# A change to a kernel

A Trainium2 kernel in raw Bass. Each change is traced through the code before it is run; then its result is given, and at the end why.

## The inputs

From the reference program:

~~~python
D_MODEL = 1024
BATCH = 1
SEQ = 1024
DEPTH = 2
CHUNK = 64
N_MIXERS = 2
POOL_WINDOWS = (2, 4, 8, 16)
N_POOL_GROUPS = len(POOL_WINDOWS)
POOL_GROUP = D_MODEL // N_POOL_GROUPS
N_HEADS = 8
HEAD_DIM = D_MODEL // N_HEADS
CONV_WIDTH = 4
D_FF = 4 * D_MODEL
RMS_EPS = 1e-6
PROJ_WIDTH = 4 * D_MODEL + 2 * N_HEADS
N_POOL_LAYERS = (DEPTH + 1) // 2
N_MLSTM_LAYERS = DEPTH // 2
kernel_name = "hybrid_pool_mlstm_sandwich_trunk"
_drawn_inputs = setup_inputs
def setup_inputs(seed: int = 0) -> dict:
    key = jax.random.key(seed)
    ks = jax.random.split(key, 20)
    nrm = jax.random.normal
    f32 = jnp.float32
    x = nrm(ks[0], (BATCH, SEQ, D_MODEL), f32)
    mix_pre_g = 1.0 + 0.02 * nrm(ks[1], (DEPTH, D_MODEL), f32)
    mix_post_g = 1.0 + 0.02 * nrm(ks[2], (DEPTH, D_MODEL), f32)
    ffn_pre_g = 1.0 + 0.02 * nrm(ks[3], (DEPTH, D_MODEL), f32)
    ffn_post_g = 1.0 + 0.02 * nrm(ks[4], (DEPTH, D_MODEL), f32)
    pool_w = nrm(ks[5], (N_POOL_LAYERS, N_POOL_GROUPS, POOL_GROUP, POOL_GROUP), f32) * POOL_GROUP ** -0.5
    pool_b = 0.02 * nrm(ks[6], (N_POOL_LAYERS, D_MODEL), f32)
    pool_scale = 1.0 + 0.1 * nrm(ks[7], (N_POOL_LAYERS, D_MODEL), f32)
    mlstm_w_in = nrm(ks[8], (N_MLSTM_LAYERS, D_MODEL, PROJ_WIDTH), f32) * D_MODEL ** -0.5
    mlstm_conv_w = nrm(ks[9], (N_MLSTM_LAYERS, CONV_WIDTH, 2 * D_MODEL), f32) * CONV_WIDTH ** -0.5
    mlstm_conv_b = 0.02 * nrm(ks[10], (N_MLSTM_LAYERS, 2 * D_MODEL), f32)
    mlstm_i_bias = 0.1 * nrm(ks[11], (N_MLSTM_LAYERS, N_HEADS), f32)
    mlstm_f_bias = (jnp.linspace(3.0, 6.0, N_HEADS, dtype=f32)[None, :]
                    + 0.1 * nrm(ks[12], (N_MLSTM_LAYERS, N_HEADS), f32))
    mlstm_head_norm_w = 1.0 + 0.02 * nrm(ks[13], (N_MLSTM_LAYERS, D_MODEL), f32)
    mlstm_w_out = nrm(ks[14], (N_MLSTM_LAYERS, D_MODEL, D_MODEL), f32) * D_MODEL ** -0.5
    mlp_w1 = nrm(ks[15], (DEPTH, D_MODEL, D_FF), f32) * D_MODEL ** -0.5
    mlp_w2 = nrm(ks[16], (DEPTH, D_FF, D_MODEL), f32) * D_FF ** -0.5
    return {"x": x, "mix_pre_g": mix_pre_g, "mix_post_g": mix_post_g,
            "ffn_pre_g": ffn_pre_g, "ffn_post_g": ffn_post_g,
            "pool_w": pool_w, "pool_b": pool_b, "pool_scale": pool_scale,
            "mlstm_w_in": mlstm_w_in, "mlstm_conv_w": mlstm_conv_w, "mlstm_conv_b": mlstm_conv_b,
            "mlstm_i_bias": mlstm_i_bias, "mlstm_f_bias": mlstm_f_bias,
            "mlstm_head_norm_w": mlstm_head_norm_w, "mlstm_w_out": mlstm_w_out,
            "mlp_w1": mlp_w1, "mlp_w2": mlp_w2}
def setup_inputs(seed=0):
    import zlib
    import numpy as np
    out = dict(_drawn_inputs(seed))
    spreads = {}
    factors = {'mix_post_g': 2.89,
     'ffn_pre_g': 9.132,
     'ffn_post_g': 8.855,
     'mlstm_conv_b': 8.0,
     'mlstm_i_bias': 64.0,
     'mlstm_head_norm_w': 26.815}
    for name, (base, spread) in spreads.items():
        noise = np.random.default_rng([zlib.crc32(name.encode()), seed]).standard_normal(out[name].shape)
        drawn = base * np.exp(spread * noise) if base else spread * noise
        out[name] = __import__('jax').numpy.asarray(drawn.astype(out[name].dtype))
    for name, factor in factors.items():
        out[name] = (out[name] * factor).astype(out[name].dtype)
    return out
~~~

## The kernel

This version passes the check below. Parts that the changes do not touch are left out, as marked.

~~~python
from contextlib import ExitStack
import numpy as np
import concourse.bass as bass
from concourse import mybir
ALU = mybir.AluOpType
ACT = mybir.ActivationFunctionType
F32 = mybir.dt.float32
F32R = mybir.dt.float32r
RADD = bass.bass_isa.ReduceOp.add
P = 128
D = 1024
SEQ = 1024
HALVES = 2
T = SEQ // HALVES
KT = D // P
D_FF = 4 * D
HEADS = 8
HEAD_DIM = D // HEADS
TAPS = 4
LC = 128
# ... lines 21 to 23 left out
HALO = 16
# ... lines 25 to 34 left out
PLAIN = 8
PAIRS = (F_TILES - PLAIN) // 2
# ... lines 37 to 45 left out
BANKS = 4
STEPS = HALVES * HEADS
A11, A12, A21, A22, S1, S2, S3, S4 = range(8)
PRODUCTS = ("P1", "P5", "P6", "P2", "P7", "P3", "P4")
# ... lines 50 to 56 stand in the diff
LAST_D = (4, 5, 6, 7, 0, 1, 2, 3)
FRONT = 3 * PLAIN
H_RING = 3
EARLY = 3
AHEAD = 4
# ... lines 62 to 67 stand in the diff
V_HEAD_NORM, V_GATE_B = 160, 168
VECS = 169
C_IDENT, C_MASK = 0, P
CONSTS = P + T
NW = len(WINDOWS)
B_SELF, B_NEXT, B_FIRST = 0, NW * P, NW * (P + HALO)
# ... lines 74 to 77 left out
def step_of(n):
    if n < NP * PAIRS:
        return SECOND_ORDER[n // PAIRS], n % PAIRS
    return "N1", n - NP * PAIRS
def plan():
    p = {"block": {}, "dram": [], "unit": [], "group": {}, "evac": [], "count": [],
         "row": [], "width": [], "end": [], "plain": {}, "pair": {}, "step": {}}
# ... lines 85 to 110 left out
        for half in range(HALVES):
# ... lines 112 to 163 left out
class OwnSteps:
    def __init__(self, engine, sem):
        self.engine, self.sem, self.n = engine, sem, 0
    def begin(self, ins):
        self.n += 1
        ins.then_inc(self.sem, 1)
# ... lines 170 to 174 left out
def build(nc, x_in, x_tokens, weights, w_first, w_second, vecs_in, consts_in, bands_in, out):
# ... lines 176 to 179 left out
    PLAIN_DONE, PAIR, STEP = plan_["plain"], plan_["pair"], plan_["step"]
# ... lines 181 to 183 left out
    with ExitStack() as ctx:
        def sb(name, shape, dt=F32):
            return ctx.enter_context(nc.sbuf_tensor(name, shape, dt))
        def psum(name, shape):
            return ctx.enter_context(nc.psum_tensor(name, shape, F32))
        def sem(name):
            return ctx.enter_context(nc.semaphore(name))
# ... lines 191 to 212 left out
        with ExitStack() as arena:
            def sb1(name, shape, dt=F32):
                return arena.enter_context(nc.sbuf_tensor(name, shape, dt))
# ... lines 216 to 220 left out
            with ExitStack() as top:
                for q in ("t1", "t3", "t2"):
                    XQ_HI[q] = top.enter_context(nc.sbuf_tensor(f"x{q}_hi", [P, 4, T], F32R))
                    XQ_LO[q] = top.enter_context(nc.sbuf_tensor(f"x{q}_lo", [P, 4, T], F32R))
                raw_odd = top.enter_context(nc.sbuf_tensor("raw_odd", [P, 2 * BLK], F32))
                sums = top.enter_context(nc.sbuf_tensor("sums", [P, 4, T], F32))
            with ExitStack() as front:
                hp_hi = front.enter_context(nc.sbuf_tensor("hp_hi", [P, PLAIN, T], F32R))
                hp_lo = front.enter_context(nc.sbuf_tensor("hp_lo", [P, PLAIN, T], F32R))
                y_part = front.enter_context(nc.sbuf_tensor("y_part", [P, KT, T], F32))
# ... lines 231 to 253 left out
            m_run = sb1("m_run", [HEADS, STEPS])
        with ExitStack() as arena:
            w2 = {}
            for q in (A11, A21, A22, A12):
# ... lines 258 to 265 stand in the diff
            x_last = arena.enter_context(nc.sbuf_tensor("x_last", [P, KT, T], F32))
        def XH(half, k):
            return XQ_HI[f"{k // 4 + 1}{half + 1}"][:, k % 4, :]
        def XL(half, k):
# ... lines 270 to 292 left out
        bank = [psum(f"bank{i}", [P, T]) for i in range(BANKS)]
        core = [psum(f"core{i}", [P, T]) for i in range(4)]
        eight = bank + core
# ... lines 296 to 317 left out
        lo_ready = sem("w_lo_ready")
# ... lines 319 to 348 left out
        w2_landed = {q: [sem(f"w2_landed{q}_{c}") for c in range(W2_CHUNKS)] for q in (A11, A21, A22, A12)}
# ... lines 350 to 355 left out
        w2_sums = sem("second_weight_sums_ready")
# ... lines 357 to 359 left out
        bank_done = sem("second_bank_done")
        y_copied = sem("y_copied")
        y_added = sem("y_added")
# ... lines 363 to 399 left out
        block = ctx.enter_context(nc.Block())
# ... lines 401 to 410 left out
        CHAIN = {key: n for n, (key, *_) in enumerate(CHAINS)}
        LAST_GROUP = {("pool", 1): ("pool", 1, 7), ("lstm", 0): ("out", 1, 7), ("lstm", 1): ("out", 3, 7)}
        NORM_POST = (0, 2, 4, 6, 8, 10, 12, 13)
        NORM_PRE = (1, 3, 5, 7, 9, 11)
# ... lines 415 to 422 stand in the diff
            return "pool", chain - 1
        def evacuated(eng, key):
            who, count = EVAC[GROUPS[key]]
# ... lines 426 to 428 left out
        def plain_bank(layer, m):
            q = (POOL_GROUPS if layer == 0 else POOL_GROUPS + LSTM_GROUPS) + m
            return bank[q % BANKS]
        def plain_of_bank(layer, b, half):
            return max(m for m in range((half + 1) * PLAIN) if plain_bank(layer, m) is bank[b])
        def second_bank(d):
# ... lines 435 to 449 stand in the diff
        def bank_complete(eng, layer, kind, at, of):
            products = list(SECOND_ORDER)
            before = layer * (2 * (KT - 1) + NP * 3)
            if kind != "N0":
                before += KT - 1 + 3 * (NP if kind == "N1" else products.index(kind))
            if at < of - 1:
                eng.wait_ge(bank_done, before + at + 1)
            elif kind == "N0":
                eng.wait_ge(group_done, PLAIN_DONE[layer, 2 * PLAIN - 1])
            else:
                n = STEPS2 - 1 if kind == "N1" else (products.index(kind) + 1) * PAIRS - 1
# ... lines 461 to 467 stand in the diff
            "residual": {2: (0,), 3: (1, 2), 4: (3,), 5: (4, 5), 6: (6,), 7: (7,)},
            "square": {3: (0, 1), 4: (2,), 5: (3, 4), 6: (5, 6), 7: (7,)},
            "add": {4: (0, 1), 5: (2,), 6: (3, 4), 7: (5, 6), 8: (7,)},
# ... lines 471 to 476 left out
        def lstm_slots(b):
            return {
                "post_square": {b: (0, 1), b + 1: (2, 3), b + 2: (4, 5), b + 3: (6, 7)},
                "post_add": {b + 1: (0, 1), b + 2: (2, 3), b + 3: (4, 5), b + 4: (6, 7)},
# ... lines 481 to 483 left out
                "add": {b + 10 + i: ks for i, ks in enumerate(SIX)},
                "root_pre": {b + 17: 1}, "recip_pre": {b + 18: 1},
                "normed": {b + 19 + i: (2 * i, 2 * i + 1) for i in range(4)},
                "high": {b + 20 + i: (2 * i, 2 * i + 1) for i in range(4)},
                "low": {b + 21 + i: (2 * i, 2 * i + 1) for i in range(4)},
# ... lines 489 to 497 stand in the diff
                         P3_AT + 6: (4,), P3_AT + 7: (5,), P3_AT + 9: (6,), P3_AT + 10: (7,)},
            "square": {P3_AT + 1: (0,), P3_AT + 2: (1,), P3_AT + 4: (2,), P3_AT + 5: (3,),
                       P3_AT + 7: (4,), P3_AT + 8: (5,), P3_AT + 10: (6,), P3_AT + 11: (7,)},
            "add": {P3_AT + 2: (0,), P3_AT + 3: (1,), P3_AT + 5: (2,), P3_AT + 6: (3,),
                    P3_AT + 8: (4,), P3_AT + 9: (5,), P3_AT + 11: (6,), N1_AT: (7,)},
            "root_pre": {N1_AT + 2: 1}, "recip_pre": {N1_AT + 2: 1},
            "normed": {N1_AT + 2: (0,), N1_AT + 3: (1, 2), N1_AT + 4: (3, 4), N1_AT + 5: (5, 6), N1_AT + 6: (7,)},
            "high": {N1_AT + 3: (0, 1), N1_AT + 4: (2, 3), N1_AT + 5: (4, 5), N1_AT + 6: (6,), N1_AT + 7: (7,)},
            "low": {N1_AT + 4: (0, 1), N1_AT + 5: (2, 3), N1_AT + 6: (4, 5), N1_AT + 7: (6, 7)},
        }
        @block.sync
        def _(sp):
            def split_done(u):
                sp.wait_ge(hi_ready, u + 1)
                sp.wait_ge(lo_ready, u + 1)
# ... lines 513 to 519 left out
            def pair_load(layer, i):
                if i == 1:
                    split_done(UNIT[BLOCK["first", layer, 1, PLAIN - 1]])
                elif i >= 2:
                    split_done(PAIR[layer, i - 2, "P4"][0])
# ... lines 525 to 534 left out
            def hidden_load(layer, n):
# ... lines 536 to 540 left out
                src = h_plain_dram[k] if kind == "N1" else h_pair_dram[k, :, H_ROW[kind], :]
                sp.dma_start(h_raw[:, at % H_RAW, :], src).then_inc(h_landed[at % H_RAW], 16)
            def second_weights(layer, q, c):
                s = slice(c * W2_PER, (c + 1) * W2_PER)
                sp.dma_start(w2[q][:, s, :], w_second[layer, q, :, s, :]).then_inc(w2_landed[q][c], 16)
            def mlp(layer):
# ... lines 547 to 554 left out
                split_done(PAIR[layer, PAIRS - 2, "P4"][0])
                sp.dma_start(raw_odd[:, :].rearrange("p (i t) -> p i t", i=AHEAD),
                             w_second[layer, A11, :, 0:AHEAD, :]).then_inc(early_landed, 16)
                pairs_stored(layer, H_RAW - 1)
                for n in range(H_RAW):
# ... lines 560 to 571 stand in the diff
                    if n == PAIRS - 2 - H_RAW:
                        pairs_stored(layer, PAIRS - 1)
                        sp.wait_ge(part_stored, 16 * (layer + 1))
                        sp.dma_start(y[0][:, :, :], y_part_dram).then_inc(part_landed, 16)
                    if n + H_RAW < STEPS2:
# ... lines 577 to 584 stand in the diff
                    if 0 <= m < PLAIN:
                        load(BLOCK["second", layer, 1, m])
            loads(0, POOL_BLOCKS)
            mlp(0)
# ... lines 589 to 591 left out
            sp.wait_ge(y_added, ADDS + ADD_END["P5"])
            sp.dma_start(x_last[:, :, :], x_scratch[1].rearrange("k p t -> p k t")).then_inc(x_last_landed, 16)
        @block.tensor
        def _(pe):
            def split_ready(n):
                pe.wait_ge(hi_ready, UNIT[n] + 1)
                pe.wait_ge(lo_ready, UNIT[n] + 1)
# ... lines 599 to 605 left out
            def sum_squares(n, tiles=range(KT), o=None, order=tuple(range(KT))):
                for k in tiles:
                    at = KT * FOREGROUND.index(n) + order.index(k)
                    pe.wait_ge(sq_ready, at + 1)
                    nc.tensor.matmul((o or core[3])[:, :], ones[:, :], (end_sq[:, k, :] if n == NORMS - 1 else squares[k]),
                                     start=(k == order[0]), stop=(k == order[-1])).then_inc(sq_summed, 1)
            def three_passes(g, row, cols_of, hi, lo, tiles, before=None, after=None):
                n, o = len(tiles), bank[g % BANKS][:, :]
# ... lines 614 to 675 left out
            def plain_first(layer, half):
# ... lines 677 to 679 left out
                for f in range(PLAIN):
# ... lines 681 to 685 left out
                    elif half:
                        pe.wait_ge(part_copied, layer * KT + bank.index(plain_bank(layer, m)) + 1)
# ... lines 688 to 704 left out
            def plain_second(layer):
                for k in range(PLAIN):
# ... lines 707 to 710 left out
                    for d in ds:
# ... lines 712 to 720 left out
                        ins = nc.tensor.matmul(o, b, hp_hi[:, k, :], start=False, stop=(k == PLAIN - 1), skip_group_check=True)
                        if d == ds[-1]:
                            ins.then_inc(group_done, 1)
                        elif k == PLAIN - 1:
                            ins.then_inc(bank_done, 1)
            def pairs_first(layer):
                for i in range(PAIRS):
                    n = layer * PAIRS + i
                    x, yb, z = pair_banks(i)
                    for name in PRODUCTS:
                        u, _ = PAIR[layer, i, name]
                        if i == 0 and name in ("P5", "P6", "P7", "P4"):
                            pe.wait_ge(t_ready, 4 * layer + {"P5": 1, "P7": 2, "P6": 3, "P4": 4}[name])
# ... lines 734 to 736 left out
                        if i == 1 and name == "P1":
                            pe.wait_ge(part_copied, (layer + 1) * KT)
                        if name == "P1" and i >= 2:
                            pe.wait_ge(c21_taken, n - 1)
                        if name == "P5" and i >= 2:
                            pe.wait_ge(c12_added, n - 1)
                        if name == "P2" and i >= 2:
                            pe.wait_ge(c11_added, n - 1)
                        if name == "P6":
                            pe.wait_ge(p1_copied, n + 1)
                        if name == "P3":
                            pe.wait_ge(p5_copied, n + 1)
                        if name == "P7":
                            pe.wait_ge(u2_copied, n + 1)
                        if name == "P4":
                            pe.wait_ge(c22_added, n + 1)
                        pe.wait_ge(hi_ready, u + 1)
                        pe.wait_ge(lo_ready, u + 1)
                        o = {"P1": x, "P6": x, "P7": x, "P4": x, "P5": yb, "P3": yb, "P2": z}[name][:, :]
                        fresh, final = name in ("P1", "P5", "P2"), name in ("P4", "P3", "P2")
                        xh, xl = XQ_HI[RIGHT[name]], XQ_LO[RIGHT[name]]
                        for k in range(4):
                            c = ROW[u] * T + k * P
                            a, b = w_hi[:, c:c + P], w_lo[:, c:c + P]
                            nc.tensor.matmul(o, a, xh[:, k, :], start=(fresh and k == 0), stop=False, skip_group_check=True)
                            nc.tensor.matmul(o, a, xl[:, k, :], start=False, stop=False, skip_group_check=True)
                            last = nc.tensor.matmul(o, b, xh[:, k, :], start=False, stop=(final and k == 3), skip_group_check=True)
                        last.then_inc(group_done, 1)
            def second_free(layer, kind, d):
                copies, adds = COPIES * layer, ADDS * layer
                if kind in ("P1", "P2"):
                    done = (layer + 1) * PAIRS - (kind == "P1")
                    pe.wait_ge(c11_added, done)
# ... lines 770 to 787 stand in the diff
                for n in range(STEPS2):
                    kind, k = step_of(n)
                    plain = kind == "N1"
                    u, _ = STEP[layer, n]
                    at = layer * STEPS2 + n
                    pe.wait_ge(hi_ready, u + 1)
                    pe.wait_ge(lo_ready, u + 1)
# ... lines 795 to 807 stand in the diff
                        nc.tensor.matmul(o[:, :], a, hl, start=False, stop=False, skip_group_check=True)
                        ins = nc.tensor.matmul(o[:, :], b, hh, start=False, stop=(final and last), skip_group_check=True)
                        if d == ds[-1]:
                            ins.then_inc(group_done, 1)
                        elif last:
                            ins.then_inc(bank_done, 1)
# ... lines 814 to 818 left out
            def turn_gates(half):
# ... lines 820 to 822 left out
                for c in range(CPH):
                    last = nc.tensor.transpose(core[3][:, c * P:(c + 1) * P], rows[:, c * LC:(c + 1) * LC], ident)
                last.then_inc(gate_cols, 1)
            def turn(j):
# ... lines 827 to 832 left out
                for c in range(CPH):
                    s = slice(c * LC, (c + 1) * LC)
                    nc.tensor.transpose(core[0][:, s], kT[:, s], ident)
                for c in range(CPH):
                    s = slice(c * LC, (c + 1) * LC)
                    nc.tensor.transpose(core[1][:, s], vT[:, s], ident)
# ... lines 839 to 870 left out
            def lstm():
                pe.wait_ge(vecs_in_s, 32)
                for j in range(STEPS + 1):
# ... lines 874 to 877 left out
                    if j < STEPS and j % HEADS == 0:
                        pe.wait_ge(hn_ready, CHAIN["mlp0", half] + 1)
                        if j == 0:
                            pe.wait_ge(y_added, ADD_END["P3"] + 1)
                        project(("gate", half), BLOCK["gate", half], half)
                    for t, work in enumerate((turn, updates, numerators, turn_back)):
                        if j == 0 and t < BANKS - 1:
                            pe.wait_ge(y_added, ADD_END["P3"] + t + 2)
                        if j == 0 and t == BANKS - 1:
                            pe.wait_ge(y_added, ADDS)
# ... lines 888 to 923 left out
            pe.wait_ge(y_added, 2 * ADDS)
# ... lines 925 to 942 left out
        def add_residual(eng, steps, chain, beside=None):
            (_, half), post, _, _ = CHAINS[chain]
            eng.wait_ge(rstd_ready, NORM_POST[chain] + 1)
            for k in range(KT):
# ... lines 947 to 958 left out
                eng.tensor_tensor(y[half][:, k, :], old, step_t[:, :], ALU.add).then_inc(xnew_ready, 1)
# ... lines 960 to 986 left out
        def _(act):
# ... lines 988 to 997 left out
            def root(n):
                src = tot
                if n in FOREGROUND:
                    act.wait_ge(sq_summed, KT * (FOREGROUND.index(n) + 1))
                    src = core[3] if n < NORMS - 1 else bank[0]
# ... lines 1003 to 1023 left out
                nc.scalar.activation(sq[:, k % 2, :], y[half][:, k, :], ACT.Square).then_inc(chain_sq, 1)
            def post_square(chain, k):
                if chain in (4, 5):
                    evacuated(act, ("out", 1 if chain == 4 else 3, k))
# ... lines 1028 to 1034 stand in the diff
                runs = CHAIN_RUNS.index(chain)
                for k in slots.get("post_square", {}).get(at, ()):
                    post_square(chain, k)
                if at in slots["root_post"]:
# ... lines 1039 to 1083 left out
            def plain(layer):
# ... lines 1085 to 1097 left out
            def pairs_first(layer):
# ... lines 1099 to 1108 left out
                for c in range(total):
# ... lines 1110 to 1113 left out
                    if name == "P1":
                        if i >= 2:
                            act.wait_ge(pair_stored[i % 2], 16 * (n // 2))
                        nc.scalar.copy(y[i % 2][:, H_ROW["P1"], :], x[:, :]).then_inc(p1_copied, 1)
                    if name == "P5":
                        nc.scalar.copy(y[i % 2][:, H_ROW["P3"], :], yb[:, :]).then_inc(p5_copied, 1)
# ... lines 1120 to 1141 left out
            def hidden_hi(layer, n):
# ... lines 1143 to 1147 left out
                elif n >= EARLY + H_RING:
                    act.wait_ge(group_done, STEP[layer, n - H_RING][1])
                elif n >= EARLY:
                    act.wait_ge(group_done, PAIR[layer, PAIRS - 1, "P4"][1])
                nc.scalar.copy(h_slot(n)[0], h_raw[:, at % H_RAW, :]).then_inc(h_hi_ready, 1)
            def second_hi(layer, n):
# ... lines 1154 to 1160 left out
                elif kind in SUM_OF:
                    act.wait_ge(w2_sums, sum_count(layer, SUM_OF[kind], i))
                else:
                    act.wait_ge(w2_landed[HELD[kind]][i // W2_PER], 16 * (layer + 1))
                act.wait_ge(group_done, BEFORE[u])
                nc.scalar.copy(w_hi[:, ROW[u] * T:(ROW[u] + 1) * T], second_weight(n)).then_inc(hi_ready, 1)
            def second_out(layer, n):
                kind, k = step_of(n)
                if kind in ("P6", "P7") and k == PAIRS - 1:
# ... lines 1170 to 1172 left out
                    for d in range(4):
                        bank_complete(act, layer, kind, d, 4)
                        nc.scalar.copy(y[1][:, d if kind == "P6" else 4 + d, :], bank[d][:, :]).then_inc(y_copied, 1)
# ... lines 1176 to 1203 left out
            def out_copy(g, k):
                n = GROUPS["out", g, k]
                act.wait_ge(group_done, COUNT[n])
                nc.scalar.copy(y[g // 2][:, k, :], bank[n % BANKS][:, :]).then_inc(evac_s["act"], 1)
            def value_copy(j):
# ... lines 1209 to 1211 left out
                nc.scalar.copy(vT[:, :], bank[GROUPS["head", j, 2] % BANKS][:, :]).then_inc(evac_s["act"], 1)
# ... lines 1213 to 1322 left out
            def by_tokens(j):
# ... lines 1324 to 1333 left out
                nc.scalar.copy(v_tok[:, :, 0:HEAD_DIM],
                               core[1][:, :].rearrange("p (c d) -> p c d", c=CPH)).then_inc(vtok_ready, 1)
# ... lines 1336 to 1430 left out
            for at, k in enumerate(LAST_D):
                act.wait_ge(y_added, ADDS + ADD_END["P3"] + at + 1)
# ... lines 1433 to 1438 left out
        def _(dve):
            steps = OwnSteps(dve, dve_own)
            norms = [0, 1, 13]
            def split_lo(n):
# ... lines 1443 to 1447 left out
                dve.tensor_tensor(w_lo[:, s], raw[:, (n % RAW) * BLK:(n % RAW + 1) * BLK],
                                  w_hi[:, s].bitcast(F32), ALU.subtract).then_inc(lo_ready, 1)
# ... lines 1450 to 1452 left out
            def token_bands(half):
# ... lines 1454 to 1459 left out
                for c in range(CPH):
# ... lines 1461 to 1463 left out
                    ins = dve.tensor_scalar(self_band[c], band_consts[:, B_SELF:B_NEXT], r, None, ALU.mult)
                    if i == 0:
                        steps.finish(ins)
                        ins = dve.tensor_scalar(
# ... lines 1468 to 1470 left out
                    ins.then_inc(bands_ready, 1)
            def pooled_low(half, k):
                at = KT * half + k
                dve.wait_ge(pooled_hi, at + 1)
                dve.scalar_tensor_tensor(out=XL(half, k), in0=core[at % 3][:, :],
                                         scalar=vecs[:, V_MIX_PRE + k:V_MIX_PRE + k + 1],
                                         in1=XH(half, k).bitcast(F32),
                                         op0=ALU.mult, op1=ALU.subtract).then_inc(pooled_ready, 1)
            def take_out(half, n0, g0, first):
                for b in range(OUT_BLOCKS):
                    split_lo(n0 + b + 1)
                    for d in range(2):
# ... lines 1483 to 1488 left out
                        dve.tensor_tensor(y[half][:, k, :], bank[g % BANKS][:, :], y[half][:, k, :],
                                          ALU.add).then_inc(evac_s["dve"], 1)
            def chain_total(k, m):
# ... lines 1492 to 1496 left out
                dve.tensor_tensor(acc[:, :], sq[:, 0, :] if k == 1 else acc[:, :], sq[:, k % 2, :],
                                  ALU.add).then_inc(chain_sum, 1)
# ... lines 1499 to 1501 left out
            def chain_residual(chain, k):
# ... lines 1503 to 1507 left out
                dve.tensor_tensor(y[half][:, k, :], xold[:, at % 2, :], step_t[:, :], ALU.add).then_inc(xnew_ready, 1)
# ... lines 1509 to 1514 left out
            def chain_low(chain, k):
# ... lines 1516 to 1519 left out
                dve.tensor_tensor(XL(half, k), y[half][:, k, :], XH(half, k).bitcast(F32),
                                  ALU.subtract).then_inc(chain_lo, 1)
# ... lines 1522 to 1548 left out
            def pair_sums(layer, i, which):
# ... lines 1550 to 1554 left out
                if which == 0:
                    if n:
                        dve.wait_ge(lo_ready, PAIR[n // PAIRS if i else layer - 1, (i - 1) % PAIRS, "P3"][0] + 1)
                    dve.tensor_tensor(s[S1], a[A21], a[A22], ALU.add).then_inc(sums_ready, 1)
                    dve.wait_ge(sums_ready, 4 * n + 1)
                    dve.tensor_tensor(s[S2], s[S1], a[A11], ALU.subtract).then_inc(sums_ready, 1)
                else:
                    dve.tensor_tensor(s[S3], a[A11], a[A21], ALU.subtract).then_inc(sums_ready, 1)
                    dve.wait_ge(sums_ready, 4 * n + 2)
                    dve.tensor_tensor(s[S4], a[A12], s[S2], ALU.subtract).then_inc(sums_ready, 1)
            def pair_lo(layer, c):
# ... lines 1566 to 1573 left out
                dve.tensor_tensor(w_lo[:, s], of, w_hi[:, s].bitcast(F32), ALU.subtract).then_inc(lo_ready, 1)
            def input_sum(layer, which):
                if which == 0:
                    dve.wait_ge(hn_ready, CHAIN["pool" if layer == 0 else "lstm", 1] + 1)
                    ins = dve.tensor_tensor(quad(0, 0), quad(1, 0), quad(0, 0), ALU.subtract)
                elif which == 1:
                    ins = dve.tensor_tensor(quad(1, 0), quad(1, 1), quad(1, 0), ALU.subtract)
                elif which == 2:
                    ins = dve.tensor_tensor(quad(1, 1), quad(1, 1), quad(0, 0), ALU.subtract)
                else:
                    ins = dve.tensor_tensor(quad(0, 1), quad(0, 1), quad(1, 1), ALU.subtract)
                ins.then_inc(t_sum, 1)
                dve.wait_ge(t_sum, 4 * layer + which + 1)
            def input_low(layer, which):
# ... lines 1588 to 1590 left out
                dve.tensor_tensor(whole(XQ_LO[name]), src, whole(XQ_HI[name]).bitcast(F32),
                                  ALU.subtract).then_inc(t_ready, 1)
            def plain_low(layer, f):
                dve.wait_ge(hp_hi_ready, layer * PLAIN + f + 1)
                dve.tensor_tensor(hp_lo[:, f, :], h_plain[:, f % 2, :], hp_hi[:, f, :].bitcast(F32),
                                  ALU.subtract).then_inc(hp_ready, 1)
            def plain(layer):
# ... lines 1598 to 1616 left out
            def hidden_sums(layer, i):
# ... lines 1618 to 1620 left out
                dve.tensor_tensor(h[:, H_ROW["P5"], :], h[:, H12, :], h[:, H_ROW["P1"], :], ALU.subtract).then_inc(h_sums, 1)
                dve.tensor_tensor(h[:, H_ROW["P7"], :], h[:, H_ROW["P3"], :], h[:, H12, :], ALU.subtract).then_inc(h_sums, 1)
                dve.wait_ge(h_sums, 4 * n + 1)
                dve.tensor_tensor(h[:, H_ROW["P6"], :], h[:, H_ROW["P3"], :], h[:, H_ROW["P5"], :], ALU.subtract).then_inc(h_sums, 1)
                dve.wait_ge(h_sums, 4 * n + 3)
                dve.tensor_tensor(h[:, H_ROW["P4"], :], h[:, H_ROW["P2"], :], h[:, H_ROW["P6"], :], ALU.subtract).then_inc(h_sums, 1)
            def pairs_first(layer):
# ... lines 1628 to 1631 left out
                for c in range(total):
# ... lines 1633 to 1638 left out
                    if name == "P2":
                        dve.wait_ge(p1_copied, n + 1)
                        r = h[:, H_ROW["P1"], :]
                        dve.tensor_tensor(r, z[:, :], r, ALU.add).then_inc(c11_added, 1)
                    if name == "P7":
                        dve.wait_ge(p5_copied, n + 1)
                        r = h[:, H_ROW["P3"], :]
                        dve.tensor_tensor(r, x[:, :], r, ALU.add).then_inc(c22_added, 1)
                    if name == "P3":
                        dve.wait_ge(u2_copied, n + 1)
                        r = h[:, H12, :]
                        dve.tensor_tensor(r, yb[:, :], r, ALU.add).then_inc(c12_added, 1)
                    if name == "P6" and i + 1 < PAIRS:
                        pair_sums(layer, i + 1, 0)
                    if name == "P2" and i + 1 < PAIRS:
# ... lines 1654 to 1660 left out
                    if name == "P5" and i:
                        hidden_sums(layer, i - 1)
                hidden_sums(layer, PAIRS - 1)
            def hidden_lo(layer, n):
# ... lines 1665 to 1667 left out
                dve.tensor_tensor(lo, h_raw[:, at % H_RAW, :], hi.bitcast(F32), ALU.subtract).then_inc(h_lo_ready, 1)
            def second_sum(layer, n):
                if n >= STEPS2:
                    return
                kind, i = step_of(n)
# ... lines 1673 to 1692 stand in the diff
                ins.then_inc(w2_sums, 1)
            def second_lo(layer, n):
                kind, i = step_of(n)
                u, _ = STEP[layer, n]
                if kind == "N1":
                    split_lo(BLOCK["second", layer, 1, i])
                    return
                dve.wait_ge(hi_ready, u + 1)
                if kind in SUM_OF:
                    dve.wait_ge(w2_sums, sum_count(layer, SUM_OF[kind], i))
                s = slice(ROW[u] * T, (ROW[u] + 1) * T)
# ... lines 1704 to 1715 stand in the diff
                    dve.wait_ge(part_landed, 16 * (layer + 1))
                if kind == "P2":
# ... lines 1718 to 1724 stand in the diff
            def second(layer):
                for n in range(EARLY, STEPS2):
                    if n == N1_AT + 1:
                        second_add(layer, n - 2)
                    if n >= AHEAD:
                        second_lo(layer, n)
                    if n < N1_AT:
# ... lines 1732 to 1737 left out
            def gates(half):
# ... lines 1739 to 1741 left out
                o = bank[g % BANKS]
                bi = V_GATE_B
                fr = GATE_ROW_F
                dve.tensor_scalar(t[1], o[fr:fr + HEADS, :], vecs[fr:fr + HEADS, bi:bi + 1], None,
                                  ALU.add).then_inc(gate_z, 1)
                steps.finish(dve.tensor_scalar(t[0], o[0:HEADS, :], vecs[0:HEADS, bi:bi + 1], None, ALU.add))
                dve.wait_ge(gate_z, half + 1)
                dve.sem_inc(evac_s["dve"], 1)
            def gate_chain(half, between):
                t = [y[half][0:HEADS, i, :] for i in range(8)]
                dve.wait_ge(gate_l, half + 1)
                steps.finish(dve.scalar_tensor_tensor(out=t[4], in0=t[1], scalar=0.0, in1=t[4],
                                                      op0=ALU.min, op1=ALU.subtract))
                for c in range(CPH):
                    s = slice(c * LC, (c + 1) * LC)
                    ins = dve.tensor_tensor_scan(t[2][:, s], zrow[:, :], t[4][:, s], 0.0, ALU.add, ALU.add)
# ... lines 1758 to 1760 left out
                for c in range(CPH):
# ... lines 1762 to 1768 left out
                    ins = dve.tensor_scalar(t[6][:, s], t[0][:, s], t[3][:, e - 1:e], None, ALU.subtract)
                steps.finish(ins)
                dve.tensor_tensor(t[7], t[2], t[3], ALU.add).then_inc(gate_args, 1)
# ... lines 1772 to 1777 left out
            def gate_columns(half):
                dve.wait_ge(gate_cols, half + 1)
                dve.tensor_copy(cols[:, half, :, :].rearrange("p c r -> p (c r)"), core[3][:, :]).then_inc(gate_cols_ready, 1)
            def conv(j, t):
# ... lines 1782 to 1787 left out
                for i in range(TAPS - 1):
                    lag = TAPS - 1 - i
                    w = vecs[:, V_CONV_W + i * 2 * HEADS + tile:V_CONV_W + i * 2 * HEADS + tile + 1]
                    ins = dve.scalar_tensor_tensor(out=dst, in0=src[:, HALO - lag:HALO + T - lag], scalar=w, in1=dst,
# ... lines 1792 to 1794 left out
                ins.then_inc(conv_ready, 1)
# ... lines 1796 to 1816 left out
            def denominators(j):
# ... lines 1818 to 1821 left out
                for b in range(2):
                    den = core[2 + b][:, 0:2 * (HEAD_DIM + 1)].rearrange("p (c w) -> p c w", c=2)[:, :, HEAD_DIM:HEAD_DIM + 1]
                    ins = dve.tensor_copy(small[:, 1, 2 * b:2 * b + 2].rearrange("p (c o) -> p c o", o=1), den)
# ... lines 1825 to 1831 left out
            def normalize(j):
# ... lines 1833 to 1835 left out
                for c in range(CPH):
                    o = (c % 2) * (HEAD_DIM + 1)
                    ins = dve.tensor_scalar(hnorm[:, c * LC:(c + 1) * LC], core[2 + c // 2][:, o:o + HEAD_DIM],
                                            small[:, 7, c:c + 1], None, ALU.mult)
                ins.then_inc(hnorm_ready, 1)
            def gate_head(j):
# ... lines 1842 to 1849 left out
                dve.tensor_tensor(hid_lo[:, j % FT, :], relu_sq[:, :], hid_hi[:, j % FT, :].bitcast(F32),
                                  ALU.subtract).then_inc(hid_ready, 1)
            def rows_for(j):
                dve.wait_ge(bcast_landed[j % 2], 32 * (j // 2 + 1))
                dve.tensor_tensor(mx_b[:, j % 2, :], mask, mx_b[:, j % 2, :], ALU.subtract).then_inc(mm_ready, 1)
# ... lines 1855 to 1873 left out
            def lstm():
                dve.wait_ge(group_done, STEP[0, STEPS2 - 1][1])
# ... lines 1876 to 1943 left out
            for k in range(KT + 1):
                if k < KT:
                    normed(dve, y[0][:, k, :], y[0][:, k, :], V_FFN_PRE + k).then_inc(hn0_part, 1)
                if k:
                    dve.wait_ge(hn0_hi, k)
                    dve.wait_ge(hn0_part, k)
                    dve.tensor_tensor(XL(0, k - 1), y[0][:, k - 1, :],
                                      XH(0, k - 1).bitcast(F32), ALU.subtract).then_inc(hn0_tiles, 1)
# ... lines 1952 to 2020 left out
~~~

## The check

Each version is built for the chip and then run in the instruction-level simulator with its race detector on. The run must end, and the outputs must be finite and agree with the reference within bounds. A version can fail by a data race, a semaphore race, a deadlock, NaN or inf, wrong values, a read of memory that it has not written, or a refusal by the build. The simulator fills memory that was never written with NaN and refuses most reads of bytes that still belong to an earlier tile.

## Change 1, to the kernel above

~~~diff
--- before.py
+++ after.py
@@ -50,7 +50,7 @@
 NP = len(PRODUCTS)
 LEFT = dict(P1=A11, P2=A12, P3=S4, P4=A22, P5=S1, P6=S2, P7=S3)
 RIGHT = dict(P1="11", P2="21", P3="22", P4="t4", P5="t1", P6="t2", P7="t3")
-SECOND_ORDER = ("P1", "P2", "P6", "P7", "P4", "P5", "P3")
+SECOND_ORDER = ("P1", "P2", "P4", "P6", "P7", "P5", "P3")
 H_ROW = dict(P1=0, P5=1, P6=2, P2=3, P7=4, P3=5, P4=6)
 H12 = 7
 STEPS2 = NP * PAIRS + PLAIN
@@ -62,6 +62,9 @@
 H_RAW = 4
 W2_CHUNKS = 4
 W2_PER = PAIRS // W2_CHUNKS
+W2_LOADS = {1: (A11, 2), 4: (A11, 3), 7: (A12, 0), 9: (A12, 1), 12: (A12, 2), 15: (A12, 3),
+            17: (A22, 0), 18: (A21, 0), 20: (A22, 1), 21: (A21, 1), 23: (A22, 2), 24: (A21, 2),
+            26: (A22, 3), 27: (A21, 3), 29: (A11, 0)}
 V_MIX_PRE, V_MIX_POST, V_FFN_PRE, V_FFN_POST = 0, 16, 32, 48
 V_POOL_B, V_POOL_S = 64, 72
 V_CONV_W, V_CONV_B = 80, 144
@@ -258,8 +261,7 @@
                 w2[q] = arena.enter_context(nc.sbuf_tensor(f"w2_{q}", [P, PAIRS, T], F32))
             h_hi = arena.enter_context(nc.sbuf_tensor("h_hi", [P, H_RING, T], F32R))
             h_lo = arena.enter_context(nc.sbuf_tensor("h_lo", [P, H_RING, T], F32R))
-            w2_sum = arena.enter_context(nc.sbuf_tensor("w2_sum", [P, 2, T], F32))
-            arena.enter_context(nc.sbuf_tensor("not_used", [P, 8 * T], F32))
+            arena.enter_context(nc.sbuf_tensor("not_used", [P, 10 * T], F32))
             h_raw = arena.enter_context(nc.sbuf_tensor("h_raw", [P, H_RAW, T], F32))
         with ExitStack() as arena:
             end_sq = arena.enter_context(nc.sbuf_tensor("end_sq", [P, KT, T], F32))
@@ -415,8 +417,8 @@
         NORMS = 14
         FOREGROUND = (0, 1, 2, 13)
         BACKGROUND = 3
-        COPIES, ADDS = 8, 28
-        ADD_END = {"P1": 4, "P2": 8, "P4": 12, "P5": 16, "P3": 20}
+        COPIES, ADDS = 8, 32
+        ADD_END = {"P1": 4, "P2": 8, "P4": 12, "P7": 16, "P5": 20, "P3": 24}
         def by(chain):
             if chain in (0, len(CHAINS) - 1):
                 return "act", int(chain > 0)
@@ -435,15 +437,13 @@
             return eight[(d + 4) % KT]
         def pair_banks(i):
             return core[0:3] if i % 2 else bank[0:3]
-        SUM_ORDER = ("P2", "P6", "P7", "P4")
-        SUM_OF = {"P6": "P6", "P7": "P7", "P5": "P2", "P3": "P4"}
-        HELD = {"P1": A11, "P2": A12, "P6": A11, "P4": A22, "P5": A21, "P3": A12}
+        SUM_ORDER = ("P4", "P6", "P7", "P5")
+        SUM_OF = {"P6": "P6", "P7": "P7", "P5": "P4", "P3": "P5"}
+        HELD = {"P1": A11, "P2": A12, "P4": A22, "P6": A11, "P7": A22, "P5": A21, "P3": A12}
         def sum_count(layer, kind, i):
             return (layer * len(SUM_ORDER) + SUM_ORDER.index(kind)) * PAIRS + i + 1
         def second_weight(n):
             kind, i = step_of(n)
-            if kind == "P7":
-                return w2_sum[:, i % 2, :]
             if n < AHEAD:
                 return raw_odd[:, n * T:(n + 1) * T]
             return w2[HELD[kind]][:, i, :]
@@ -461,7 +461,7 @@
                 eng.wait_ge(group_done, STEP[layer, n][1])
         CHAIN_RUNS = (1, 2, 3, 4, 5, 6)
         CHAIN_SUMS = {1: 0, 2: 1, 3: 3, 4: 5, 5: 7, 6: 9}
-        P4_AT, P5_AT, P3_AT, N1_AT = (SECOND_ORDER.index("P4") * PAIRS, SECOND_ORDER.index("P5") * PAIRS,
+        P7_AT, P5_AT, P3_AT, N1_AT = (SECOND_ORDER.index("P7") * PAIRS, SECOND_ORDER.index("P5") * PAIRS,
                                       SECOND_ORDER.index("P3") * PAIRS, NP * PAIRS)
         FIRST_SLOTS = {
             "root_post": {1: 1}, "recip_post": {2: 1},
@@ -489,9 +489,9 @@
             }
         LSTM_SLOTS = {3: lstm_slots(5), 4: lstm_slots(HEAD_BLOCKS * (HEADS + 1) + 1)}
         SECOND_SLOTS = {
-            "post_square": {P4_AT + 2: (0,), P4_AT + 3: (1,), P4_AT + 4: (2,), P4_AT + 5: (3,),
+            "post_square": {P7_AT + 2: (0,), P7_AT + 3: (1,), P7_AT + 4: (2,), P7_AT + 5: (3,),
                             P5_AT + 4: (4,), P5_AT + 5: (5,), P5_AT + 6: (6,), P5_AT + 7: (7,)},
-            "post_add": {P4_AT + 3: (0,), P4_AT + 4: (1,), P4_AT + 5: (2,), P4_AT + 6: (3,),
+            "post_add": {P7_AT + 3: (0,), P7_AT + 4: (1,), P7_AT + 5: (2,), P7_AT + 6: (3,),
                          P5_AT + 5: (4,), P5_AT + 6: (5,), P5_AT + 7: (6,), P5_AT + 8: (7,)},
             "root_post": {P5_AT + 11: 1}, "recip_post": {P5_AT + 11: 1},
             "residual": {P3_AT: (0,), P3_AT + 1: (1,), P3_AT + 3: (2,), P3_AT + 4: (3,),
@@ -560,12 +560,7 @@
                     hidden_load(layer, n)
                 pair_store(layer, PAIRS - 2)
                 sp.wait_ge(group_done, PAIR[layer, PAIRS - 1, "P4"][1])
-                chunks = [(A11, 1), (A11, 2), (A11, 3), (A11, 0)] + [(A12, c) for c in range(W2_CHUNKS)]
-                for c in range(W2_CHUNKS):
-                    chunks += [(A21, c), (A22, c)]
-                for q, c in chunks[:3]:
-                    second_weights(layer, q, c)
-                chunks = chunks[3:]
+                second_weights(layer, A11, 1)
                 for s in range(2):
                     sp.wait_ge(plain_stored[s], 16 * (layer + 1) * PLAIN // 2)
                 for n in range(STEPS2):
@@ -577,8 +572,8 @@
                         hidden_load(layer, n + H_RAW)
                     if n == 3:
                         pair_store(layer, PAIRS - 1)
-                    if n % 3 < 2 and chunks:
-                        second_weights(layer, *chunks.pop(0))
+                    if n in W2_LOADS:
+                        second_weights(layer, *W2_LOADS[n])
                     m = n + 4 - N1_AT
                     if m == 0:
                         split_done(PAIR[layer, PAIRS - 1, "P4"][0])
@@ -770,18 +765,18 @@
                     pe.wait_ge(c12_added, done)
                     pe.wait_ge(c21_taken, done)
                     pe.wait_ge(plain_taken, (layer + 1) * HALVES * PLAIN)
+                elif kind == "P4":
+                    pe.wait_ge(y_added, adds + ADD_END["P1"] + d + 1)
                 elif kind == "P6":
                     pe.wait_ge(y_added, adds + d + 1)
                 elif kind == "P7":
                     pe.wait_ge(y_copied, copies + d + 1)
-                elif kind == "P4":
-                    pe.wait_ge(y_copied, copies + 4 + d + 1)
                 elif kind == "P5":
-                    pe.wait_ge(y_added, adds + ADD_END["P1"] + d + 1)
+                    pe.wait_ge(y_added, adds + ADD_END["P2"] + d + 1)
                 elif kind == "P3":
-                    pe.wait_ge(y_added, adds + ADD_END["P4"] + d + 1)
+                    pe.wait_ge(y_added, adds + ADD_END["P7"] + d + 1)
                 elif d >= 4:
-                    pe.wait_ge(y_added, adds + ADD_END["P2"] + d - 4 + 1)
+                    pe.wait_ge(y_copied, copies + d + 1)
                 else:
                     pe.wait_ge(y_added, adds + ADD_END["P5"] + d + 1)
             def second(layer):
@@ -795,13 +790,13 @@
                     pe.wait_ge(h_lo_ready, at + 1)
                     first, last = k == 0, k == (PLAIN if plain else PAIRS) - 1
                     ds = LAST_D if plain else range(4)
-                    fresh = kind in ("N1", "P1", "P2", "P5")
-                    final = kind in ("N1", "P4", "P2", "P3")
+                    fresh = kind in ("N1", "P1", "P2", "P4", "P5")
+                    final = kind in ("N1", "P2", "P4", "P7", "P3")
                     hh, hl = h_slot(n)
                     for d in ds:
                         if first:
                             second_free(layer, kind, d)
-                        o = second_bank(d) if plain else (bank if kind in ("P1", "P6", "P7", "P4") else core)[d]
+                        o = second_bank(d) if plain else (bank if kind in ("P1", "P6", "P7") else core)[d]
                         c = ROW[u] * T + d * P
                         a, b = w_hi[:, c:c + P], w_lo[:, c:c + P]
                         nc.tensor.matmul(o[:, :], a, hh, start=(fresh and first), stop=False, skip_group_check=True)
@@ -1028,7 +1023,7 @@
                 elif chain == 3:
                     act.wait_ge(y_added, ADDS)
                 else:
-                    act.wait_ge(y_added, ADDS * (chain == 6) + ADD_END["P2" if k < 4 else "P4"])
+                    act.wait_ge(y_added, ADDS * (chain == 6) + ADD_END["P2" if k < 4 else "P7"])
                 chain_square(chain, k, CHAIN_SUMS[chain])
             def chain_slot(chain, slots, at):
                 (_, half), _, pre, _ = CHAINS[chain]
@@ -1673,20 +1668,19 @@
                 if kind not in SUM_ORDER:
                     return
                 a11, a12, a21, a22 = (w2[q][:, i, :] for q in (A11, A12, A21, A22))
-                if kind == "P2":
+                if kind == "P4":
                     dve.wait_ge(w2_landed[A21][i // W2_PER], 16 * (layer + 1))
                     dve.wait_ge(w2_landed[A22][i // W2_PER], 16 * (layer + 1))
                     ins = dve.tensor_tensor(a21, a21, a22, ALU.add)
                 elif kind == "P6":
                     dve.wait_ge(w2_landed[A11][i // W2_PER], 16 * (layer + 1))
-                    dve.wait_ge(w2_sums, sum_count(layer, "P2", i))
+                    dve.wait_ge(w2_sums, sum_count(layer, "P4", i))
                     dve.wait_ge(lo_ready, STEP[layer, i][0] + 1)
                     ins = dve.tensor_tensor(a11, a21, a11, ALU.subtract)
                 elif kind == "P7":
                     dve.wait_ge(w2_sums, sum_count(layer, "P6", i))
-                    if i >= 2:
-                        dve.wait_ge(lo_ready, STEP[layer, n - 2][0] + 1)
-                    ins = dve.tensor_tensor(w2_sum[:, i % 2, :], a22, a11, ALU.subtract)
+                    dve.wait_ge(lo_ready, STEP[layer, SECOND_ORDER.index("P4") * PAIRS + i][0] + 1)
+                    ins = dve.tensor_tensor(a22, a22, a11, ALU.subtract)
                 else:
                     dve.wait_ge(lo_ready, STEP[layer, PAIRS + i][0] + 1)
                     ins = dve.tensor_tensor(a12, a12, a11, ALU.subtract)
@@ -1704,12 +1698,18 @@
                 dve.tensor_tensor(w_lo[:, s], second_weight(n), w_hi[:, s].bitcast(F32), ALU.subtract).then_inc(lo_ready, 1)
             def second_add(layer, n):
                 kind, k = step_of(n)
-                if k != (PLAIN if kind == "N1" else PAIRS) - 1 or kind in ("P6", "P7"):
+                if k != (PLAIN if kind == "N1" else PAIRS) - 1 or kind == "P6":
                     return
                 if kind == "N1":
                     for at, d in enumerate(LAST_D):
                         bank_complete(dve, layer, kind, at, KT)
                         dve.tensor_tensor(y[1][:, d, :], second_bank(d)[:, :], y[1][:, d, :], ALU.add).then_inc(y_added, 1)
+                    return
+                if kind == "P7":
+                    dve.wait_ge(y_added, ADDS * layer + ADD_END["P4"])
+                    for d in range(4, KT):
+                        dve.wait_ge(y_copied, COPIES * layer + d + 1)
+                        dve.tensor_tensor(y[0][:, d, :], y[1][:, d, :], y[0][:, d, :], ALU.add).then_inc(y_added, 1)
                     return
                 half, r = {"P1": (0, 0), "P2": (0, 0), "P4": (0, 4), "P5": (1, 4), "P3": (1, 0)}[kind]
                 if kind == "P1":
@@ -1718,7 +1718,7 @@
                     dve.wait_ge(y_added, ADDS * layer + ADD_END["P1"])
                 if kind in ("P5", "P3"):
                     dve.wait_ge(y_copied, COPIES * (layer + 1))
-                o = core if kind in ("P2", "P5", "P3") else bank
+                o = core if kind in ("P2", "P4", "P5", "P3") else bank
                 for d in range(4):
                     bank_complete(dve, layer, kind, d, 4)
                     dve.tensor_tensor(y[half][:, r + d, :], o[d][:, :], y[half][:, r + d, :], ALU.add).then_inc(y_added, 1)
~~~

### Trace

1. Hunks in order.
 - `SECOND_ORDER` moves P4 from fifth to third.
 - `W2_LOADS` maps SP steps to weight chunks.
 - `w2_sum` goes; `not_used` grows from 8T to 10T.
 - `ADDS` 28→32; `ADD_END` gains P7.
 - `SUM_ORDER`, `SUM_OF`, `HELD` change; P7's left operand now sits in `w2[A22]`.
 - `P4_AT` becomes `P7_AT`, with its slots.
 - SP issues one chunk early and the rest by table.
 - `second_free` waits are rewritten.
 - P4 becomes fresh and uses `core`; P7 becomes final.
 - `post_square` uses P7's count.
 - `second_sum` writes S3 in place over a22.
 - `second_add` gains a P7 branch that adds y[1][4..7] to y[0][4..7].

2. Numbers. PLAIN=8 and PAIRS=12, because D_FF/P is 32 tiles. The phases start at P1 0, P2 12, P4 24, P6 36, P7 48, P5 60, P3 72, N1 84, and STEPS2=92. P7_AT is 48, which is where P4_AT stood before, so the slots keep their step numbers.

3. Space: w2_sum (2T) plus not_used (8T) equals 10T. `h_raw` keeps its address, and nothing is allocated in place of w2_sum. Does any name still read `w2_sum`? `second_weight` lost its P7 case and `second_sum` its write; no other printed line names it.

4. Algebra. The old bank chain accumulated P1, P6, P7, P4 into `bank` and added the result to y[0][4..7]. Now P4 goes fresh into `core` and is added to y[0][4+d]. P7 then finishes the bank sum P1+P6+P7, ACT copies it to y[1][4+d], and DVE adds it to y[0][4+d]. The total is the same. y[1][4..7] still receives P5 on top; y[1][0..3] holds P1+P6 and receives P5+P3 from `core`, since P3 is not fresh.
 The weights: S1 = a21+a22 in a21, S2 = S1−a11 in a11, S3 = a22−S2 = A11−A21 in a22, S4 = a12−S2 in a12. `HELD` maps P7 to A22, P5 to A21 and P3 to A12, which fits `LEFT`.

5. PSUM accumulation. P6 and P7 have start=False and continue on P1's banks, which nothing printed writes during steps 12–35, since P2 and P4 use `core`. By the Trainium skill's PSUM page, a first matmul with the flag clears only its own bank's bits. P4's first matmul is in core[d], another bank, so P1's partial sum survives.

6. PSUM reuse through `second_free`, layer 0.
 - P4, core[d]: y_added ≥ 4+d+1, meaning P2's adds 5..8.
 - P6, bank[d]: ≥ d+1, P1's adds.
 - P7: y_copied ≥ d+1, P6's copies.
 - P5, core[d]: ≥ 8+d+1, P4's adds 9..12.
 - P3: ≥ 16+d+1, P5's adds 17..20.
 - N1, d≥4: `second_bank(d)` is eight[(d+4)%8] = bank[d−4], last read by ACT's P7 copy, number 4+(d−4)+1 = d+1; the wait is exactly `copies + d + 1`.
 - N1, d<4: core[d], ≥ 20+d+1, P3's adds 21..24.
 Each bank's last reader is the one waited for. Layer 1 adds 32 and 8.

7. Counts. Adds per layer are P1 4, P2 4, P4 4, P7 4, P5 4, P3 4, N1 8, which is 32. `ADD_END` follows the emission order. The lstm, final and x_last waits use these names symbolically. `bank_complete` uses `products.index(kind)`, and every product phase still gives three bank_done increments, so that count follows the new order.

8. `second_add` reads. P4 reads y[0][4+d], filled by the part DMA; P1's `part_landed` wait was passed earlier on DVE. P7 reads y[0][d], written by P4's add: `y_added ≥ ADD_END["P4"]` closes that read-after-write, and `y_copied ≥ d+1` closes y[1][d], since ACT's P7 copies are numbers 5..8. P5 then overwrites y[1][4+d], which P7's add read on the same engine; P5's `bank_complete` waits on matmuls before which PE waited for `lo_ready` increments that DVE made after that add, so the read precedes the write. N1 at d≥4 reads y[1][d] written by P5's add on DVE: is that ordered? `bank_complete` for N1 waits on matmuls which follow P3's, and PE waited there for P5's adds. Closed.

9. In-place S3. Writing a22 at i needs P4's hi and lo copies and the P4-phase sum to have finished reading. `lo_ready ≥ STEP[P4*PAIRS+i]+1` covers lo, and lo waits for hi. The sum's read is covered by the chain P7 waits P6's sum, P6 waits P4's sum. ACT's hi for P7 waits `sum_count(P7, i)`. S4 reads a11 and needs P6's sum finished: P7's sums earlier on DVE waited up to P6 i=11. It overwrites a12 after `STEP[layer, PAIRS+i]`, which is still P2. S2 over a11 waits P1's lo at step i.

10. Sum numbering: the emission order by step is P4 24, P6 36, P7 48, P5 60, equal to `SUM_ORDER`. The call of `second_sum` is in lines left out; its lead is not visible.

11. Loads. The table holds 15 entries plus (A11,1): A11 all four, A12 0–3, A22 0–3, A21 0–3, 16 distinct. Could a load come too late and deadlock? SP step n stands behind hidden_load(n+4), which should need slot n%4 released; that wait line is left out. First trips: A11 chunk 2 is issued at 1 for unit 6, chunk 3 at 4 for unit 9. Middle: A12,0 at 7 for unit 12; A22,0 at 17 and A21,0 at 18 for the sum of step 24. Last: A21,3 at 27 for step 33; A11,0 at 29 for step 36. The margin is five steps or more, against leads of about three or four (`EARLY`, `AHEAD`). Early A11 chunk 0 is not missed, because steps 0–3 read `raw_odd`.

12. Loads against older bytes: every load is issued later than before. (A11,0) was at step 0, (A12,0) at 1, and A21/A22 began at 7 and 9; so no new overlap with the front arena's readers appears. Layer 1's loads still follow `group_done` of layer 1's last P4 pair.

13. x_last. It sits after end_sq, 16–32 KiB into the arena, over A11 rows 8–11 and A21 rows 0–3. S4 now reads a11 during the P5 phase, up to i=11. The DMA waits `ADDS + ADD_END["P5"]`, P5's last add at the end of step 71. DVE issues every S4 sum before that add and completes in order; P5's hi and lo reads of a21 precede its matmuls. Closed.

14. New cross-wait: DVE's P7 add waits for ACT's copies, which need PE's step 59. ACT's first wait on that add is post_square k=4 at P5_AT+4 = 64 (`ADD_END["P7"]` = 16), some steps after the copies are due. post_square k<4 needs 8, long passed. No cycle shows.

15. Weighing. No fault was found. The riskiest new access is S3 written over a22, closed by `dve.wait_ge(lo_ready, STEP[layer, SECOND_ORDER.index("P4") * PAIRS + i][0] + 1)` with the chain of sum waits. The residue is deadlock from unseen leads against the late `W2_LOADS`. The forecast is a pass.

Verdict before the run: it passes the check (chance of passing: 85 in 100).

### Result

The version passed the check. It also gave the right result on a Trainium2 chip.

## Why change 1 passed

A near version failed with a data race:

~~~text
PsumBankConflict: PSUM bank conflict (core 0): DVE READ(bank0) and the earlier Activation READ(bank0) both use PSUM bank 0, partitions 0-31, and nothing orders them: the earlier instruction is Activation instruction #559 and engine DVE is only synchronized with Activation instructions through #558.
Prior Instruction I-13205 : ACT TensorCopy wait:S[second_bank_done]>=20 out=[dt.float32@y1_set+2048:[[4096, 128], [1, 512]]] in=[dt.float32@bank0_set:[[512, 128], [1, 512]]]  update:S[y_copied]++1
[cut]
~~~

From that version to this one:

~~~diff
--- before.py
+++ after.py
@@ -778,5 +778,4 @@
                 elif d >= 4:
                     pe.wait_ge(y_copied, copies + d + 1)
-                    pe.wait_ge(y_added, adds + ADD_END["P4"] + d - 4 + 1)
                 else:
                     pe.wait_ge(y_added, adds + ADD_END["P5"] + d + 1)
@@ -1707,11 +1706,15 @@
                         dve.tensor_tensor(y[1][:, d, :], second_bank(d)[:, :], y[1][:, d, :], ALU.add).then_inc(y_added, 1)
                     return
-                half, r = {"P1": (0, 0), "P2": (0, 0), "P4": (0, 4), "P7": (0, 4), "P5": (1, 4), "P3": (1, 0)}[kind]
+                if kind == "P7":
+                    dve.wait_ge(y_added, ADDS * layer + ADD_END["P4"])
+                    for d in range(4, KT):
+                        dve.wait_ge(y_copied, COPIES * layer + d + 1)
+                        dve.tensor_tensor(y[0][:, d, :], y[1][:, d, :], y[0][:, d, :], ALU.add).then_inc(y_added, 1)
+                    return
+                half, r = {"P1": (0, 0), "P2": (0, 0), "P4": (0, 4), "P5": (1, 4), "P3": (1, 0)}[kind]
                 if kind == "P1":
                     dve.wait_ge(part_landed, 16 * (layer + 1))
                 if kind == "P2":
                     dve.wait_ge(y_added, ADDS * layer + ADD_END["P1"])
-                if kind == "P7":
-                    dve.wait_ge(y_added, ADDS * layer + ADD_END["P4"])
                 if kind in ("P5", "P3"):
                     dve.wait_ge(y_copied, COPIES * (layer + 1))
~~~

The easiest place to break is the end of P7. The sums P1+P6+P7 then lie in `bank[0..3]`, and two consumers need them: ACT, whose `second_out` copies them to `y[1]` rows 4 to 7, and DVE, which must add them to `y[0]` rows 4 to 7.

The near version let DVE read the bank itself, through the table entry `"P7": (0, 4)` and `o[d]`. Its `bank_complete` orders that read behind PE only. The message's ACT copy waits for `second_bank_done` 20, which is 7 + 3·4 + 0 + 1, so P7 at d=0. Its output offset 2048 is row 4. DVE's read of `bank0` was synchronized with ACT only through #558, not #559. The message does not print the DVE instruction; it is likely P7's add at d=0.

The PSUM page gives the rule: two engines may not access one bank and quadrant at once, two reads included.

Here DVE reads ACT's SBUF copy instead, after `dve.wait_ge(y_copied, COPIES * layer + d + 1)`, which is copy 5 to 8 in layer 0. ACT is then the bank's only reader, so N1's single wait `copies + d + 1` is enough before the bank is overwritten.

The trace in hindsight. Step 8 decided it: the P7 add reads `y[1][d]` behind `y_copied ≥ d+1`, copies 5 to 8. With step 6's N1 count d+1, it closes the place where the near version raced.

Step 12 is false in "every load is issued later than before": (A11,1) is still issued before the loop, as it was; the other fifteen move later. Its finding of no new overlap is unaffected.

The remaining numbers recount correctly, among them the smallest load margin of five steps and the 32 adds.

Steps 10 and 11 rested on left-out lines, for the call of `second_sum` and the waits in `hidden_load`. The pass settles the deadlock doubt for this build. Step 15 named S3 over a22 as the riskiest access; the near run points to the bank read.

To carry over. When a change gives a finished PSUM bank a second consumer on another engine, check that the two reads are ordered by a semaphore, or that the second engine reads the first one's SBUF copy behind that copy's count.
